# Encoder layer with modulated gated feed-forwards, windowed attention and convolution

A Trainium2 kernel in Tile, and a series of changes to it. Each change is traced through the code, then its result is given.

The kernel runs 256 rows of width 2048 through a gated feed-forward, a mixing block of attention and depthwise convolution, and a second gated feed-forward, each with a pre-norm and a gated residual held in `x`. Weights arrive in `raw` chunks on the sync queue, are split into `hi` and `lo` float32r parts by ScalarE and VectorE, and enter three matmuls per block that accumulate in PSUM tiles of tag `mm`. The modulation vectors come from `mod_sum`, which accumulates `w_ada` rows times `cact` on VectorE, and `mod_cols`, which transposes the sums and adds over partitions. Generators called lanes are stepped by `tick()` between matmul chunks, so that modulation, attention and convolution work is traced among the weight groups. Tile supplies the semaphores, and slots shared by tag decide when a buffer can be written again.

## The inputs

The reference program's inputs, by name, type and shape:

~~~text
x: float32 [1, 256, 2048]
c: float32 [1, 2048]
w_ada: float32 [1, 2048, 18432]
b_ada: float32 [1, 18432]
ffn1_pre_g: float32 [1, 2048]
ffn1_w_gate: float32 [1, 2048, 5632]
ffn1_w_up: float32 [1, 2048, 5632]
ffn1_w_down: float32 [1, 5632, 2048]
ffn1_post_g: float32 [1, 2048]
mix_pre_g: float32 [1, 2048]
w_in: float32 [1, 2048, 5120]
conv_w: float32 [1, 31, 1024]
conv_b: float32 [1, 1024]
conv_ln_g: float32 [1, 1024]
conv_ln_b: float32 [1, 1024]
attn_out_g: float32 [1, 1024]
conv_out_g: float32 [1, 1024]
w_out: float32 [1, 2048, 2048]
mix_post_g: float32 [1, 2048]
ffn2_pre_g: float32 [1, 2048]
ffn2_w_gate: float32 [1, 2048, 5632]
ffn2_w_up: float32 [1, 2048, 5632]
ffn2_w_down: float32 [1, 5632, 2048]
ffn2_post_g: float32 [1, 2048]
~~~

## The kernel

This version passes the check below.

~~~python
from contextlib import ExitStack
import numpy as np
import concourse.bass as bass
import concourse.tile as tile
from concourse import mybir
from concourse._compat import with_exitstack
F32 = mybir.dt.float32
F32R = mybir.dt.float32r
AF = mybir.ActivationFunctionType
ALU = mybir.AluOpType
AX = mybir.AxisListType
PSUM = bass.MemoryType.PSUM
P = 128
D = 2048
S = 256
NT = S // P
F = 5632
NK = D // P
BLK = 512
HD = 128
HEADS = 8
HB = 4
AW = 1024
CW = 1024
NCT = CW // P
TAPS = 31
PAD = TAPS // 2
EPS = 1e-6
CH = 2
MW = 1024
HEAD = 4
TAIL = 4
JF = 4
CRATE = 1.8
LRATE = 0.72
MRATE = 0.8
RD = 2
AD = 2
UD = 1
RAW = 7
HILO = 4
SLOT = 4 * (S + 2 * PAD)
STAGES1 = ((0, 4), (4, 8), (8, 12), (12, 16))
STAGES2 = ((0, 4), (4, 10), (10, 16))
@with_exitstack
def encoder_layer(ctx, tc, a, consts, out):
    nc = tc.nc
    keep = ctx.enter_context(tc.tile_pool(name="keep", bufs=1))
    wpool = ctx.enter_context(tc.tile_pool(name="wpool", bufs=HILO))
    mpool = ctx.enter_context(tc.tile_pool(name="mpool", bufs=2))
    work = ctx.enter_context(tc.tile_pool(name="work", bufs=1))
    psum = ctx.enter_context(tc.tile_pool(name="psum", bufs=3 * NT, space=PSUM))
    tpsum = ctx.enter_context(tc.tile_pool(name="tpsum", bufs=2, space=PSUM))
    def f32(t):
        return t.bitcast(F32)
    def tr_ps(name):
        return tpsum.tile([P, 512], F32, tag="tr", name=name)
    def mm_ps(name):
        return [psum.tile([P, BLK], F32, tag="mm", name=f"{name}_t{t}") for t in range(NT)]
    def small(name, n, dt=F32):
        return work.tile([P, n], dt, tag="small", bufs=12, name=name)
    def junk(name):
        return work.tile([P, BLK], F32, tag="junk", name=name)
    lanes = []
    def lane(gen, rate):
        entry = [gen, rate, 0.0]
        lanes.append(entry)
        return entry
    def step(entry):
        try:
            next(entry[0])
        except StopIteration:
            lanes.remove(entry)
    later = []
    def defer(chunks, fn):
        later.append([chunks, fn])
    def tick():
        for entry in list(later):
            entry[0] -= 1
            if entry[0] <= 0:
                later.remove(entry)
                entry[1]()
        for entry in list(lanes):
            entry[2] += entry[1]
            while entry[2] >= 1.0 and entry in lanes:
                entry[2] -= 1.0
                step(entry)
    def drain(entry):
        while entry in lanes:
            step(entry)
    def drain_all():
        for entry in list(lanes):
            drain(entry)
    ident = keep.tile([P, P], F32, name="ident")
    crow = work.tile([NK, P], F32, tag="rows", name="crow")
    nc.scalar.dma_start(crow, a["c"].rearrange("o (j p) -> (o j) p", p=P))
    nc.scalar.dma_start(ident, consts["ident"])
    ones = keep.tile([P, P], F32, name="ones")
    nc.vector.memset(ones, 1.0)
    mhalf = keep.tile([P, 1], F32, name="mhalf")
    nc.vector.memset(mhalf, -0.5)
    cact = keep.tile([P, NK], F32, name="cact")
    ps = tr_ps("ps_c")
    nc.tensor.transpose(ps[:, :NK], crow, ident[:NK, :NK])
    nc.scalar.activation(cact, ps[:, :NK], AF.Silu)
    pcols = {}
    def load_cols(names, i):
        rows = work.tile([P, P], F32, tag="rows", name=f"rows{i}")
        at = 0
        for name in names:
            n = a[name].shape[1] // P
            nc.gpsimd.dma_start(rows[at:at + n, :], a[name].rearrange("o (j p) -> (o j) p", p=P))
            pcols[name] = (at, n, i)
            at += n
        prm = keep.tile([P, sum(a[n].shape[1] for n in names) // P], F32, name=f"prm{i}")
        ps = tr_ps(f"ps_prm{i}")
        nc.tensor.transpose(ps[:, :at], rows[:at, :], ident[:at, :at])
        nc.scalar.copy(prm[:, :at], ps[:, :at])
        pcols[i] = prm
    def pcol(name, j=None):
        o, n, i = pcols[name]
        prm = pcols[i]
        return prm[:, o:o + n] if j is None else prm[:, o + j:o + j + 1]
    x = keep.tile([P, NT, D], F32, name="x")
    w_ada = a["w_ada"]
    b_ada = a["b_ada"]
    def mod_sum(vs, c0, n):
        both = mpool.tile([P, MW], F32, tag="acc", name=f"acc{vs[0]}_{c0}")
        nc.gpsimd.memset(both, 0.0)
        accs = []
        for m, v in enumerate(vs):
            n0 = v * D + c0
            acc = both[:, m * n:(m + 1) * n]
            nc.gpsimd.dma_start(acc[0:1, :], b_ada[0:1, n0:n0 + n])
            accs.append(acc)
        kt = CH * BLK // n
        for j0 in range(0, NK, kt):
            ws = []
            for v in vs:
                n0 = v * D + c0
                raw = wpool.tile([P, CH, BLK], F32, tag="raw", bufs=RAW, name=f"ada{v}_{c0}_{j0}")
                w = raw.rearrange("p a b -> p (a b)").rearrange("p (j n) -> p j n", n=n)
                nc.sync.dma_start(w, w_ada[j0 * P:(j0 + kt) * P, n0:n0 + n].rearrange(
                    "(j p) n -> p j n", p=P))
                ws.append(w)
            for j in range(kt):
                for w, acc in zip(ws, accs):
                    nc.vector.scalar_tensor_tensor(acc, w[:, j, :], cact[:, j0 + j:j0 + j + 1], acc,
                                                   op0=ALU.mult, op1=ALU.add)
            for v in vs:
                yield
        return accs
    def mod_cols(vs, dsts, c0, n):
        accs = yield from mod_sum(vs, c0, n)
        for v, dst, acc in zip(vs, dsts, accs):
            for m in range(0, n, BLK):
                nj = min(BLK, n - m) // P
                ps = tr_ps(f"psc{v}_{c0 + m}")
                for j in range(nj):
                    nc.tensor.transpose(ps[:, j * P:(j + 1) * P], acc[:, m + j * P:m + (j + 1) * P],
                                        ident)
                jk = junk(f"jc{v}_{c0 + m}")
                for j in range(nj):
                    d = (c0 + m) // P + j
                    nc.scalar.activation(jk[:, :P], ps[:, j * P:(j + 1) * P], AF.Copy,
                                         accum_out=dst[:, d:d + 1])
    def affine_tiles(i):
        return (keep.tile([P, NK], F32, name=f"A{i}"), keep.tile([P, NK], F32, name=f"B{i}"))
    def mod_affine(vsh, vsc, gname, A, B, c0, n):
        if 2 * n <= MW:
            yield from mod_cols((vsc, vsh), (A, B), c0, n)
        else:
            yield from mod_cols((vsc,), (A,), c0, n)
            yield from mod_cols((vsh,), (B,), c0, n)
        j0, j1 = c0 // P, (c0 + n) // P
        nc.vector.scalar_tensor_tensor(A[:, j0:j1], A[:, j0:j1], 1.0, pcol(gname)[:, j0:j1],
                                       op0=ALU.add, op1=ALU.mult)
    def mod_gate(v, gname, factor, gc):
        for c0 in range(0, D, MW):
            yield from mod_cols((v,), (gc,), c0, MW)
        nc.vector.scalar_tensor_tensor(gc, gc, factor, pcol(gname), op0=ALU.mult, op1=ALU.mult)
    def gate_tile(gc, i):
        G = [slot(f"a{p}4", [P, NT, BLK], f"G{i}{p}") for p in "hl"]
        for n in range(0, D, BLK):
            ps = tr_ps(f"psg{i}_{n}")
            for j in range(BLK // P):
                g = gc[:, n // P + j:n // P + j + 1]
                nc.tensor.matmul(ps[:, j * P:(j + 1) * P], g.to_broadcast([P, P]), ident,
                                 start=True, stop=True)
            nc.scalar.copy(G[n // MW][:, n % MW // BLK, :], ps)
        return G
    def slot(tag, shape, name, dt=F32):
        n = int(np.prod(shape[1:]))
        t = work.tile([P, SLOT if tag in ("ah5", "al5") else 4 * S], dt, tag=tag, name=name)[:, :n]
        if len(shape) == 3:
            t = t.rearrange("p (a b) -> p a b", b=shape[2])
        elif len(shape) == 4:
            t = t.rearrange("p (a b c) -> p a b c", b=shape[2], c=shape[3])
        return t
    class Parts:
        def __init__(self, base, tag, slots):
            self.base, self.tag, self.hi, self.lo = base, tag, [], []
            for i in slots:
                self.add(i)
        def add(self, i):
            self.put(len(self.hi), f"{self.tag}h{i}", f"{self.tag}l{i}")
        def put(self, n, hi, lo):
            for parts, tag, p in ((self.hi, hi, "h"), (self.lo, lo, "l")):
                parts.extend([None] * (n + 1 - len(parts)))
                parts[n] = slot(tag, [P, 4, S], f"{self.base}{p}{n}", F32R)
        def h(self, k, n=1):
            return self.hi[k // 4][:, k % 4:k % 4 + n, :]
        def l(self, k, n=1):
            return self.lo[k // 4][:, k % 4:k % 4 + n, :]
    def wchunk(w, r0, kt, cols, name):
        raw = wpool.tile([P, CH, BLK], F32, tag="raw", bufs=RAW, name=f"raw_{name}")
        hi = wpool.tile([P, CH, BLK], F32R, tag="hi", name=f"hi_{name}")
        lo = wpool.tile([P, CH, BLK], F32R, tag="lo", name=f"lo_{name}")
        r, h, l = raw[:, :kt, :], hi[:, :kt, :], lo[:, :kt, :]
        n = BLK // len(cols)
        for m, n0 in enumerate(cols):
            nc.sync.dma_start(r[:, :, m * n:(m + 1) * n],
                              w[r0:r0 + kt * P, n0:n0 + n].rearrange("(j p) n -> p j n", p=P))
        nc.scalar.copy(h, r)
        nc.vector.tensor_tensor(l, r, f32(h), op=ALU.subtract)
        return h, l
    class Group:
        def __init__(self, ps, xT, w, k0, nk, n0, name, first=True, last=True, kx=0):
            self.ps, self.xT, self.w, self.k0, self.nk, self.name = ps, xT, w, k0, nk, name
            self.cols = n0 if isinstance(n0, tuple) else (n0,)
            self.first, self.last, self.kx = first, last, kx
            self.chunks = -(-nk // CH)
        def load(self, c):
            kt = min(CH, self.nk - c * CH)
            return wchunk(self.w, (self.k0 + c * CH) * P, kt, self.cols, f"{self.name}_{c}")
        def products(self, c, t, hl):
            ts = slice(t * P, (t + 1) * P)
            o = self.ps[t]
            for j in range(min(CH, self.nk - c * CH)):
                k = c * CH + j
                xh = self.xT.h(self.kx + k)[:, 0, ts]
                xl = self.xT.l(self.kx + k)[:, 0, ts]
                h, l = hl[0][:, j, :], hl[1][:, j, :]
                nc.tensor.matmul(o, xh, h, start=self.first and k == 0, stop=False)
                nc.tensor.matmul(o, xh, l, start=False, stop=False)
                nc.tensor.matmul(o, xl, h, start=False, stop=self.last and k == self.nk - 1)
    def in_step(work):
        hls = [g.load(c) for g, c in work]
        for t in range(NT):
            for (g, c), hl in zip(work, hls):
                g.products(c, t, hl)
        for _ in work:
            tick()
    def group(*args, head=0, tail=0, **kw):
        g = Group(*args, **kw)
        head = min(head, g.chunks - tail)
        mid = range(head, g.chunks - tail)
        for cs in (range(head), *([c] for c in mid), range(g.chunks - tail, g.chunks)):
            in_step([(g, c) for c in cs])
    def square_sum(src, dst, name):
        nc.scalar.activation(junk(name)[:, :src.shape[-1]], src, AF.Square, accum_out=dst)
    def rstd_parts(ssp, n, name, act=False):
        k = ssp.shape[-1]
        ms, r = small(f"s_{name}", 1), small(name, 1)
        if act:
            nc.scalar.activation(junk(f"j_{name}")[:, :k], ssp, AF.Copy, scale=1.0 / n, bias=EPS / k,
                                 accum_out=ms)
        else:
            nc.vector.tensor_reduce(ms, ssp, axis=AX.X, op=ALU.add)
            nc.vector.tensor_scalar(ms, ms, 1.0 / n, EPS, op0=ALU.mult, op1=ALU.add)
        nc.gpsimd.tensor_tensor(r, ms, mhalf, op=ALU.pow)
        return r
    def diag_of(r, name, act=False):
        d = work.tile([P, P], F32, tag="diag", bufs=2, name=name)
        if act:
            nc.scalar.activation(d, ident, AF.Copy, scale=r)
        else:
            nc.vector.tensor_scalar(d, ident, r, None, op0=ALU.mult)
        return d
    def split_to(dst, k, n, src, ts=slice(0, S)):
        hi, lo = dst.h(k, n)[:, :, ts], dst.l(k, n)[:, :, ts]
        nc.scalar.copy(hi, src)
        nc.vector.tensor_tensor(lo, src, f32(hi), op=ALU.subtract)
    def pre_norm(hT, dg, A, B, j0, j1, i, t0=0, t1=NT):
        n = (t1 - t0) * P
        for j in range(j0, j1, 2):
            ps = tr_ps(f"pst{i}_{j}_{t0}")
            hf = work.tile([P, 2, S], F32, tag="hf", bufs=2, name=f"hf{i}_{j}_{t0}")
            h = hf[:, :, :n]
            for jj in range(2):
                o = ps[:, jj * S:jj * S + n]
                for t in range(t0, t1):
                    nc.tensor.matmul(o[:, (t - t0) * P:(t - t0 + 1) * P],
                                     x[:, t, (j + jj) * P:(j + jj + 1) * P], dg[t],
                                     start=True, stop=True)
                nc.scalar.activation(h[:, jj, :], o, AF.Identity,
                                     bias=B[:, j + jj:j + jj + 1], scale=A[:, j + jj:j + jj + 1])
            split_to(hT, j, 2, h, slice(t0 * P, t1 * P))
    def transposed(src, ps, n=2):
        for jj in range(n):
            for t in range(NT):
                nc.tensor.transpose(ps[:, jj * S + t * P:jj * S + (t + 1) * P],
                                    src[:, t, jj * P:(jj + 1) * P], ident)
        return ps.rearrange("p (j s) -> p j s", s=S)
    def post_block(f, ssp, G, t, db):
        square_sum(f[db][:, t, :], ssp[:, t * 4 + db:t * 4 + db + 1], "jp")
        nc.vector.tensor_tensor(f[db][:, t, :], f[db][:, t, :], G[db // 2][:, db % 2, :],
                                op=ALU.mult)
    def f_tiles(i, tags=("fs0", "fs1", "fs2", "fs3")):
        return [slot(tag, [P, NT, BLK], f"f{i}_{db}") for db, tag in enumerate(tags)]
    def post_rstd(ssp, i, t):
        return rstd_parts(ssp[:, t * 4:(t + 1) * 4], D, f"pr{i}_{t}")
    def post_add(f, r, i, t):
        sx = small(f"sx{i}_{t}", 4)
        for db in range(4):
            xs = x[:, t, db * BLK:(db + 1) * BLK]
            nc.vector.scalar_tensor_tensor(xs, f[db][:, t, :], r, xs, op0=ALU.mult, op1=ALU.add)
            square_sum(xs, sx[:, db:db + 1], "jx")
        return diag_of(rstd_parts(sx, D, f"r{i}_{t}"), f"dg{i}_{t}")
    def next_norm(f, ssp, A, B, j1, i):
        hT = Parts(f"h{i}", "h", range(4))
        jh = min(HEAD * CH, j1)
        dg = [post_add(f, post_rstd(ssp, i, 0), i, 0)]
        pre_norm(hT, dg, A, B, 0, JF, i, 0, 1)
        dg.append(post_add(f, post_rstd(ssp, i, 1), i, 1))
        pre_norm(hT, dg, A, B, JF, jh, i, 0, 1)
        pre_norm(hT, dg, A, B, 0, jh, i, 1, 2)
        pre_norm(hT, dg, A, B, jh, j1, i)
        return hT, dg
    def act_out(aT, i, gs, pu, name):
        k0 = 4 * len(aT.hi)
        ac = work.tile([P, NT, BLK], F32, tag="ac", name=f"ac{name}")
        for t in range(NT):
            nc.vector.tensor_tensor(ac[:, t, :], pu[t], gs[:, t, :], op=ALU.mult)
        def turn(q):
            src = transposed(ac[:, :, q * 256:(q + 1) * 256], tr_ps(f"pa{name}_{q}"))
            split_to(aT, k0 + 2 * q, 2, src)
        aT.add(i)
        defer(AD, lambda: turn(0))
        defer(AD + 1, lambda: turn(1))
    def gs_tile(name):
        return work.tile([P, NT, BLK], F32, tag="gs", name=f"gs{name}")
    def ffn_up(aT, slot_i, hT, wg, wu, b, i):
        pg = mm_ps(f"pg{i}_{b}")
        group(pg, hT, wg, 0, NK, b * BLK, f"g{i}_{b}")
        gs = gs_tile(f"{i}_{b}")
        for t in range(NT):
            nc.scalar.activation(gs[:, t, :], pg[t], AF.Silu)
        pu = mm_ps(f"pu{i}_{b}")
        group(pu, hT, wu, 0, NK, b * BLK, f"u{i}_{b}")
        act_out(aT, slot_i, gs, pu, f"{i}_{b}")
    def ffn_down(f, aT, wd, ba, bb, th, G, ssp, i):
        for db in range(4):
            pd = mm_ps(f"pd{i}_{th}_{db}")
            group(pd, aT, wd, ba * 4, (bb - ba) * 4, db * BLK, f"d{i}_{th}_{db}",
                  tail=TAIL if th == 1 and db == 3 else 0)
            for t in range(NT):
                if th == 0:
                    nc.scalar.copy(f[db][:, t, :], pd[t])
                else:
                    nc.vector.tensor_tensor(f[db][:, t, :], pd[t], f[db][:, t, :], op=ALU.add)
                if th == 1:
                    post_block(f, ssp, G, t, db)
    ROUNDS = ((0, 6, (0, 1, 2, 3, 4, 5)), (6, 11, (0, 1, 2, 3, 5)))
    def ffn_start(hT, wg, wu, i, stages, mods_of, norm_of, last_lane, begin=None):
        nb = ROUNDS[0][1]
        aT = Parts(f"a{i}_0", "a", ())
        sums = {}
        for b in range(nb):
            for n, w in enumerate("gu"):
                sums[w, b] = slot(f"a{'hl'[n]}{b}" if b < 4 else f"fs{2 * (b - 4) + n}",
                                  [P, NT, BLK], f"sum{w}{i}_{b}")
        def open_group(w, b, s, ka, kb, ps, first=True, last=True):
            wt = wg if w == "g" else wu
            return Group(ps, hT, wt, ka, kb - ka, b * BLK, f"{w}{i}_{b}_{s}_{ka}", kx=ka,
                         first=first, last=last)
        def run(g):
            for c in range(g.chunks):
                in_step([(g, c)])
        order = [(w, b) for b in range(nb) for w in "gu"]
        for s, (k0, k1) in enumerate(stages):
            begun, ahead = {}, 0
            if s == 0 and begin:
                begun, ahead = begin(open_group, run, order)
            nxt = None
            if s + 1 < len(stages):
                nxt = lane(mods_of(s + 1), 4 * (stages[s + 1][1] - k1) / (nb * (k1 - k0) - 2 - ahead))
            else:
                lane(*last_lane)
            for w, b in order:
                if nxt is not None and (w, b) == order[-1]:
                    drain(nxt)
                    norm_of(s + 1)
                ps, ka = begun.get((w, b), (None, k0))
                if ps is None:
                    ps = mm_ps(f"p{w}{i}_{b}_{s}")
                if ka < k1:
                    run(open_group(w, b, s, ka, k1, ps, first=ka == k0))
                dst = sums[w, b]
                for t in range(NT):
                    if s == 0:
                        nc.scalar.copy(dst[:, t, :], ps[t])
                    else:
                        nc.vector.tensor_tensor(dst[:, t, :], ps[t], dst[:, t, :], op=ALU.add)
                if s + 1 == len(stages):
                    if w == "g":
                        gs = gs_tile(f"{i}_{b}")
                        for t in range(NT):
                            nc.scalar.activation(gs[:, t, :], dst[:, t, :], AF.Silu)
                    else:
                        act_out(aT, ROUNDS[0][2][b], gs, [dst[:, t, :] for t in range(NT)], f"{i}_{b}")
        return aT
    def ffn_rest(hT, aT, wg, wu, wd, gate, i):
        for th, (ba, bb, slots) in enumerate(ROUNDS):
            if th > 0:
                aT = Parts(f"a{i}_{th}", "a", ())
                for b in range(ba, bb):
                    ffn_up(aT, slots[b - ba], hT, wg, wu, b, i)
            else:
                f = f_tiles(i)
                ssp = small(f"ssp{i}", 8)
            G = gate() if th == 1 else None
            ffn_down(f, aT, wd, ba, bb, th, G, ssp, i)
        return f, ssp
    A1, B1 = affine_tiles(1)
    A2, B2 = affine_tiles(2)
    A3, B3 = affine_tiles(3)
    def stage_mods(vsh, vsc, gname, A, B, k0, k1):
        while k0 < k1:
            n = min(BLK // P, k1 - k0)
            yield from mod_affine(vsh, vsc, gname, A, B, k0 * P, n * P)
            k0 += n
    def ffn1_mods(s):
        return stage_mods(0, 1, "ffn1_pre_g", A1, B1, *STAGES1[s])
    def ffn2_mods(s):
        return stage_mods(6, 7, "ffn2_pre_g", A3, B3, *STAGES2[s])
    sx = [small(f"sx0_{t}", 4) for t in range(NT)]
    first = ffn1_mods(0)
    for n in range(4 * STAGES1[0][1]):
        next(first)
        if n % 2 == 1 and n < 8:
            db = n // 2
            for t in range(NT):
                xs = x[:, t, db * BLK:(db + 1) * BLK]
                nc.sync.dma_start(xs, a["x"][t * P:(t + 1) * P, db * BLK:(db + 1) * BLK])
                square_sum(xs, sx[t][:, db:db + 1], "jx")
        if n == 0:
            load_cols(("ffn1_pre_g", "mix_pre_g", "ffn2_pre_g", "ffn1_post_g", "mix_post_g",
                       "ffn2_post_g"), 0)
    dg = [diag_of(rstd_parts(sx[t], D, f"r0_{t}", act=True), f"dg0_{t}", act=True) for t in range(NT)]
    for _ in first:
        pass
    hT = Parts("h1", "h", range(4))
    pre_norm(hT, dg, A1, B1, *STAGES1[0], "1_0")
    def begin2(open_group, run, order):
        gs, k1 = {}, STAGES2[0][1]
        for w, b in order[:2]:
            ps = mm_ps(f"p{w}2_{b}_0")
            gs[w, b] = open_group(w, b, 0, 0, k1, ps)
        in_step([(g, c) for g in gs.values() for c in range(g.chunks)])
        return {k: (g.ps, k1) for k, g in gs.items()}, k1
    load_cols(("conv_b", "conv_ln_g", "conv_ln_b", "attn_out_g", "conv_out_g"), 1)
    g1, g2, g3 = [keep.tile([P, NK], F32, name=f"gc{i}") for i in (1, 2, 3)]
    def later_mods():
        yield from mod_gate(2, "ffn1_post_g", 0.5, g1)
        for c0 in range(0, D, MW):
            yield from mod_affine(3, 4, "mix_pre_g", A2, B2, c0, MW)
        yield from mod_gate(5, "mix_post_g", 1.0, g2)
    aT = ffn_start(hT, a["ffn1_w_gate"], a["ffn1_w_up"], 1, STAGES1, ffn1_mods,
                   lambda s: pre_norm(hT, dg, A1, B1, *STAGES1[s], f"1_{s}"),
                   (later_mods(), LRATE))
    f, ssp = ffn_rest(hT, aT, a["ffn1_w_gate"], a["ffn1_w_up"], a["ffn1_w_down"],
                      lambda: gate_tile(g1, 1), 1)
    drain_all()
    hT, dg = next_norm(f, ssp, A2, B2, NK, 2)
    w_in = a["w_in"]
    cos = work.tile([P, NT, HD // 2], F32, name="cos")
    sin = work.tile([P, NT, 2, HD // 2], F32, name="sin")
    lnc = work.tile([P, NT, S], F32, name="lnc")
    nc.sync.dma_start(cos, consts["cos"].rearrange("(t p) h -> p t h", p=P))
    nc.sync.dma_start(sin, consts["sin"].rearrange("(t p) (r h) -> p t r h", p=P, r=2))
    nc.sync.dma_start(lnc, consts["lnc"].rearrange("(t p) k -> p t k", p=P))
    cw = work.tile([P, NCT, TAPS], F32, name="cw")
    cwr = work.tile([TAPS, CW], F32, tag="gs", name="cwr")
    nc.sync.dma_start(cwr, a["conv_w"])
    for ct in range(NCT):
        ps = tr_ps(f"pcw{ct}")
        nc.tensor.transpose(ps[:, :TAPS], cwr[:, ct * P:(ct + 1) * P], ident[:TAPS, :TAPS])
        nc.scalar.copy(cw[:, ct, :], ps[:, :TAPS])
    UW = S + 2 * PAD
    uT = [slot(f"a{p}5", [P, 4, UW], f"uT{p}") for p in "hl"]
    co = [slot(f"ah{i}", [P, 4, S], f"co{i}") for i in range(2)]
    attn = [slot(f"ah{2 + i}", [P, NT, BLK], f"attn{i}") for i in range(2)]
    for u in uT:
        nc.gpsimd.memset(u[:, :, :PAD], 0.0)
        nc.gpsimd.memset(u[:, :, PAD + S:], 0.0)
    def in_group(o, name, head=0):
        ps = mm_ps(f"p{name}")
        group(ps, hT, w_in, 0, NK, o, name, head=head)
        return ps
    def conv():
        for ct in range(0, NCT, 2):
            for k in range(TAPS):
                for c in (ct, ct + 1):
                    d = co[c // 4][:, c % 4, :]
                    src = uT[c // 4][:, c % 4, k:k + S]
                    w = cw[:, c, k:k + 1]
                    if k == 0:
                        nc.vector.tensor_scalar(d, src, w, pcol("conv_b", c), op0=ALU.mult,
                                                op1=ALU.add)
                    else:
                        nc.vector.scalar_tensor_tensor(d, src, w, d, op0=ALU.mult, op1=ALU.add)
                yield
    def rope_T(pt, name, tag):
        src = [p.rearrange("p (h r e) -> p h r e", h=HB, r=2) for p in pt]
        ra = gs_tile(f"ra_{name}")
        rb = work.tile([P, NT, BLK], F32, tag="ac", name=f"rb_{name}")
        rav = ra.rearrange("p t (h r e) -> p t h r e", h=HB, r=2)
        rbv = rb.rearrange("p t (h r e) -> p t h r e", h=HB, r=2)
        c = [cos[:, t, None, None, :].to_broadcast([P, HB, 2, HD // 2]) for t in range(NT)]
        for t in range(NT):
            nc.vector.tensor_tensor(rav[:, t], src[t], c[t], op=ALU.mult)
            for r in range(2):
                sg = sin[:, t, r, None, :].to_broadcast([P, HB, HD // 2])
                nc.vector.tensor_tensor(rbv[:, t, :, r, :], src[t][:, :, 1 - r, :], sg, op=ALU.mult)
            nc.gpsimd.tensor_tensor(ra[:, t, :], ra[:, t, :], rb[:, t, :], op=ALU.add)
        T = slot(tag, [P, HB, S], f"T{name}")
        def turn(q):
            pst = transposed(ra[:, :, q * 256:(q + 1) * 256], tr_ps(f"prt_{name}_{q}"))
            nc.scalar.copy(T[:, 2 * q:2 * q + 2, :], pst)
        defer(RD, lambda: turn(0))
        defer(RD + 1, lambda: turn(1))
        return T
    scale = HD ** -0.5
    v_of = {}
    sa = small("sa", 4)
    def attention(hb, qT, kT):
        eTs = [slot(f"al{2 + i}", [P, 2, NT, S], f"eT{hb}_{i}") for i in range(2)]
        sms, zs = {}, {}
        def scores(h):
            pss = tr_ps(f"pss{hb}_{h}")
            for t in range(NT):
                nc.tensor.matmul(pss[:, t * S:(t + 1) * S], qT[:, h, t * P:(t + 1) * P], kT[:, h, :],
                                 start=True, stop=True)
            sm = work.tile([P, NT, S], F32, tag="hf", bufs=2, name=f"sm{hb}_{h}")
            nc.vector.scalar_tensor_tensor(sm, pss.rearrange("p (t k) -> p t k", k=S), scale, lnc,
                                           op0=ALU.mult, op1=ALU.add)
            nmx = small(f"nmx{hb}_{h}", NT)
            nc.vector.tensor_reduce(nmx, sm, axis=AX.X, op=ALU.max, negate=True)
            z = work.tile([P, NT], F32, tag="z", bufs=5, name=f"z{hb}_{h}")
            for t in range(NT):
                nc.scalar.activation(sm[:, t, :], sm[:, t, :], AF.Exp, bias=nmx[:, t:t + 1], scale=1.0,
                                     accum_out=z[:, t:t + 1])
            nc.vector.reciprocal(z, z)
            sms[h], zs[h] = sm, z
        def turn(h):
            pse = tr_ps(f"pse{hb}_{h}")
            for kt in range(NT):
                for t in range(NT):
                    nc.tensor.transpose(pse[:, kt * S + t * P:kt * S + (t + 1) * P],
                                        sms[h][:, t, kt * P:(kt + 1) * P], ident)
            nc.scalar.copy(eTs[h // 2][:, h % 2], pse.rearrange("p (k s) -> p k s", s=S))
        def output(h):
            eT, v = eTs[h // 2][:, h % 2], v_of[hb]
            pso = tr_ps(f"pso{hb}_{h}")
            for t in range(NT):
                for kt in range(NT):
                    nc.tensor.matmul(pso[:, t * HD:(t + 1) * HD], eT[:, kt, t * P:(t + 1) * P],
                                     v[:, kt, h * HD:(h + 1) * HD], start=(kt == 0), stop=(kt == NT - 1))
            for t in range(NT):
                nc.scalar.activation(attn[hb][:, t, h * HD:(h + 1) * HD], pso[:, t * HD:(t + 1) * HD],
                                     AF.Copy, scale=zs[h][:, t:t + 1])
        for _ in range(RD + 1):
            yield
        for n in range(HB + 1):
            if n < HB:
                scores(n)
                yield
            if n > 0:
                turn(n - 1)
                yield
        while hb not in v_of:
            yield
        for h in range(HB):
            output(h)
            yield
        for t in range(NT):
            square_sum(attn[hb][:, t, :], sa[:, t * 2 + hb:t * 2 + hb + 1], "ja")
    mT = Parts("m", "h", ())
    def attn_parts(hb, hi, lo):
        mT.put(hb, hi, lo)
        for q in range(2):
            k = hb * 4 + 2 * q
            src = transposed(attn[hb][:, :, q * 256:(q + 1) * 256], tr_ps(f"pma{k}"))
            h = work.tile([P, 2, S], F32, tag="hf", bufs=2, name=f"hfm_{k}")
            for jj in range(2):
                nc.scalar.activation(h[:, jj, :], src[:, jj, :], AF.Copy,
                                     scale=pcol("attn_out_g", k + jj))
            split_to(mT, k, 2, h)
            yield
    def heads(hb):
        qT = rope_T(in_group(hb * BLK, f"q{hb}"), f"q{hb}", f"fs{2 * hb}")
        kT = rope_T(in_group(AW + hb * BLK, f"k{hb}"), f"k{hb}", f"fs{2 * hb + 1}")
        def chain():
            yield from attention(hb, qT, kT)
            yield
            yield from attn_parts(hb, *(("fs0", "fs1") if hb == 0 else ("hh1", "hl1")))
        att = chain()
        if hb == 1:
            att = lane(att, 1.0)
        pv = in_group(2 * AW + hb * BLK, f"v{hb}")
        v = slot(f"al{hb}", [P, NT, BLK], f"v{hb}")
        for t in range(NT):
            nc.scalar.copy(v[:, t, :], pv[t])
        v_of[hb] = v
        return att
    def chan_sum(src, name):
        ps = tr_ps(name)
        for ct in range(NCT):
            nc.tensor.matmul(ps[:, :S], ones, src(ct), start=(ct == 0), stop=(ct == NCT - 1))
        return ps[:, :S]
    def co_at(ct):
        return co[ct // 4][:, ct % 4, :]
    def rstd_cols(ps, n, name):
        rep = work.tile([P, S], F32, tag="ln", name=f"rep{name}")
        nc.scalar.activation(rep, ps, AF.Copy, scale=1.0 / n, bias=EPS)
        yield
        pt = tr_ps(f"pt{name}")
        for t in range(NT):
            nc.tensor.transpose(pt[:, t * P:(t + 1) * P], rep[:, t * P:(t + 1) * P], ident)
        r = small(f"rc{name}", NT)
        nc.vector.tensor_copy(r, pt.rearrange("p (t s) -> p t s", s=P)[:, :NT, 0])
        nc.gpsimd.tensor_tensor(r, r, mhalf.to_broadcast([P, NT]), op=ALU.pow)
        return r
    def layer_norm():
        sqt = [slot(f"a{p}5", [P, 4, S], f"sq{p}") for p in "hl"]
        def sq(ct):
            return sqt[ct // 4][:, ct % 4, :]
        mu = work.tile([P, S], F32, tag="ln", name="mu")
        nc.scalar.activation(mu, chan_sum(co_at, "psmu"), AF.Copy, scale=1.0 / CW)
        yield
        for ct in range(NCT):
            nc.vector.tensor_tensor(co_at(ct), co_at(ct), mu, op=ALU.subtract)
            nc.scalar.activation(sq(ct), co_at(ct), AF.Square)
            if ct % 4 == 3:
                yield
        yield
        rl = yield from rstd_cols(chan_sum(sq, "psvar"), CW, "l")
        yield
        ps = tr_ps("psrl")
        for t in range(NT):
            nc.tensor.matmul(ps[:, t * P:(t + 1) * P], rl[:, t:t + 1].to_broadcast([P, P]), ident,
                             start=True, stop=True)
        rlr = work.tile([P, S], F32, tag="ln", name="rlr")
        nc.scalar.copy(rlr, ps[:, :S])
        yield
        for ct in range(NCT):
            c = co_at(ct)
            nc.vector.tensor_tensor(c, c, rlr, op=ALU.mult)
            nc.scalar.activation(c, c, AF.Silu, bias=pcol("conv_ln_b", ct),
                                 scale=pcol("conv_ln_g", ct))
            if ct % 2 == 1:
                yield
        for ct in range(0, NCT, 2):
            if ct % 4 == 0:
                mT.put(2 + ct // 4, f"hh{2 + ct // 4}", f"hl{2 + ct // 4}")
            h = work.tile([P, 2, S], F32, tag="hf", bufs=2, name=f"hfc_{ct}")
            for jj in range(2):
                nc.scalar.activation(sq(ct + jj), co_at(ct + jj), AF.Square)
                nc.vector.tensor_scalar(h[:, jj, :], co_at(ct + jj), pcol("conv_out_g", ct + jj), None,
                                        op0=ALU.mult)
            split_to(mT, 8 + ct, 2, h)
            yield
        rc["conv"] = yield from rstd_cols(chan_sum(sq, "pscr"), CW, "c")
    def conv_chain():
        yield from conv()
        conv_entry[1] = 1.0
        while 1 not in v_of:
            yield
        yield from layer_norm()
    rc = {}
    QC = BLK // 2
    conv_entry = None
    for g in range(CW // QC):
        ps = in_group((3 * AW + g * QC, 3 * AW + CW + g * QC), f"c{g}", head=HEAD if g == 0 else 0)
        gs = gs_tile(f"c{g}")
        ac = work.tile([P, NT, BLK], F32, tag="ac", name=f"cac{g}")
        for t in range(NT):
            nc.scalar.activation(gs[:, t, :QC], ps[t][:, QC:], AF.Sigmoid)
            nc.vector.tensor_tensor(ac[:, t, :QC], ps[t][:, :QC], gs[:, t, :QC], op=ALU.mult)
        def turn(g=g, ac=ac):
            nonlocal conv_entry
            src = transposed(ac[:, :, :QC], tr_ps(f"pcu{g}"))
            c = 2 * (g % 2)
            nc.scalar.copy(uT[g // 2][:, c:c + 2, PAD:PAD + S], src)
            if g == 0:
                conv_entry = lane(conv_chain(), CRATE)
        defer(UD, turn)
    G2 = gate_tile(g2, 2)
    att0 = lane(heads(0), 1.0)
    att1 = heads(1)
    drain(att0)
    att1[1] = 1.4
    mods = lane(ffn2_mods(0), MRATE)
    f = f_tiles("m", ("fs2", "fs3", "al0", "al1"))
    ssp = small("sspm", 8)
    w_out = a["w_out"]
    pos = [mm_ps(f"po{db}") for db in range(3)]
    for db in range(3):
        group(pos[db], mT, w_out, 0, 4, db * BLK, f"oa{db}", last=False)
    drain(att1)
    ra = [rstd_parts(sa[:, t * 2:t * 2 + 2], AW, f"ra{t}") for t in range(NT)]
    for db in range(4):
        if db < 3:
            po = pos[db]
            group(po, mT, w_out, 4, 4, db * BLK, f"ob{db}", first=False, kx=4)
        else:
            po = mm_ps("po3")
            group(po, mT, w_out, 0, 8, db * BLK, "oa3")
        for t in range(NT):
            nc.scalar.activation(f[db][:, t, :], po[t], AF.Copy, scale=ra[t])
    drain(conv_entry)
    drain(mods)
    r2 = rc["conv"]
    for db in range(4):
        po = mm_ps(f"pc{db}")
        group(po, mT, w_out, 8, 8, db * BLK, f"oc{db}", kx=8, tail=TAIL if db == 3 else 0)
        for t in range(NT):
            nc.vector.scalar_tensor_tensor(f[db][:, t, :], po[t], r2[:, t:t + 1],
                                           f[db][:, t, :], op0=ALU.mult, op1=ALU.add)
            post_block(f, ssp, G2, t, db)
    hT, dg = next_norm(f, ssp, A3, B3, STAGES2[0][1], 3)
    aT = ffn_start(hT, a["ffn2_w_gate"], a["ffn2_w_up"], 2, STAGES2, ffn2_mods,
                   lambda s: pre_norm(hT, dg, A3, B3, *STAGES2[s], f"3_{s}"),
                   (mod_gate(8, "ffn2_post_g", 0.5, g3), 0.3), begin2)
    f, ssp = ffn_rest(hT, aT, a["ffn2_w_gate"], a["ffn2_w_up"], a["ffn2_w_down"],
                      lambda: gate_tile(g3, 3), 2)
    for t in range(NT):
        r = post_rstd(ssp, 4, t)
        for db in range(4):
            s = slice(db * BLK, (db + 1) * BLK)
            o = f[db][:, t, :]
            nc.vector.scalar_tensor_tensor(o, o, r, x[:, t, s], op0=ALU.mult, op1=ALU.add)
            nc.sync.dma_start(out[t * P:(t + 1) * P, s], o)
def _constants():
    half = HD // 2
    inv = np.float32(10000.0) ** (-np.arange(half, dtype=np.float32) / np.float32(half))
    ang = np.arange(S, dtype=np.float32)[:, None] * inv.astype(np.float32)[None, :]
    ang = ang.astype(np.float64)
    i = np.arange(S)[:, None]
    j = np.arange(S)[None, :]
    count = np.zeros((S, S), np.int64)
    for window, dilation in ((128, 1), (512, 4), (2048, 16)):
        n = window // (2 * dilation)
        count += ((i - j) % dilation == 0) & (np.abs(i - j) // dilation <= n)
    lnc = np.where(count > 0, np.log(np.maximum(count, 1)), -1e30)
    return {
        "ident": np.eye(P, dtype=np.float32),
        "cos": np.cos(ang).astype(np.float32),
        "sin": np.concatenate([-np.sin(ang), np.sin(ang)], axis=1).astype(np.float32),
        "lnc": lnc.astype(np.float32),
    }
_LAYERED = ("w_ada", "ffn1_w_gate", "ffn1_w_up", "ffn1_w_down", "w_in", "conv_w", "w_out",
            "ffn2_w_gate", "ffn2_w_up", "ffn2_w_down", "x")
_INS = ("x", "c", "w_ada", "b_ada", "ffn1_pre_g", "ffn1_w_gate", "ffn1_w_up", "ffn1_w_down",
        "ffn1_post_g", "mix_pre_g", "w_in", "conv_w", "conv_b", "conv_ln_g", "conv_ln_b",
        "attn_out_g", "conv_out_g", "w_out", "mix_post_g", "ffn2_pre_g", "ffn2_w_gate",
        "ffn2_w_up", "ffn2_w_down", "ffn2_post_g")
def kernel(**inputs):
    import concourse.bacc as _bacc
    from concourse.bass_utils import run_bass_kernel_spmd as _run
    nc = _bacc.Bacc("TRN2", target_bir_lowering=False, num_devices=1)
    arrays, a, consts = {}, {}, {}
    for name in _INS:
        v = np.ascontiguousarray(inputs[name])
        if name in _LAYERED:
            v = v.reshape(v.shape[1:])
        arrays[f"in_{name}"] = v
        a[name] = nc.dram_tensor(f"in_{name}", v.shape, mybir.dt.from_np(v.dtype),
                                 kind="ExternalInput").ap()
    for name, v in _constants().items():
        arrays[f"const_{name}"] = v
        consts[name] = nc.dram_tensor(f"const_{name}", v.shape, mybir.dt.from_np(v.dtype),
                                      kind="ExternalInput").ap()
    out = nc.dram_tensor("out", (S, D), F32, kind="ExternalOutput").ap()
    with tile.TileContext(nc) as tc:
        encoder_layer(tc, a, consts, out)
    r = _run(nc, [arrays], core_ids=[0])
    return r.results[0]["out"].reshape(1, S, D)
~~~

## The check

Each version is built for the chip and then run in the instruction-level simulator with its race detector on. The run must end, and the outputs must be finite and agree with the reference within bounds. A version can fail by a data race (a PSUM bank conflict among them), a semaphore race, a deadlock, NaN or inf, wrong values, a read of memory that it has not written, or a refusal by the build. The simulator fills memory that was never written with NaN and refuses most reads of bytes that still belong to an earlier tile. Tile gives a tile its slot at its first write; tiles of one tag take their slots in the order in which the code first writes them, while other ready work may be reordered; a deadlock over slots is found when the kernel is built.

## Change 1, to the kernel above

~~~diff
--- before.py
+++ after.py
@@ -40,7 +40,7 @@
 RAW = 7
 HILO = 4
 SLOT = 4 * (S + 2 * PAD)
-STAGES1 = ((0, 4), (4, 8), (8, 12), (12, 16))
+STAGES1 = ((0, 2), (2, 4), (4, 8), (8, 12), (12, 16))
 STAGES2 = ((0, 4), (4, 10), (10, 16))
 @with_exitstack
 def encoder_layer(ctx, tc, a, consts, out):
@@ -105,7 +105,7 @@
     nc.scalar.activation(cact, ps[:, :NK], AF.Silu)
     pcols = {}
     def load_cols(names, i):
-        rows = work.tile([P, P], F32, tag="rows", name=f"rows{i}")
+        rows = work.tile([P, P], F32, tag="rows", bufs=3, name=f"rows{i}")
         at = 0
         for name in names:
             n = a[name].shape[1] // P
@@ -123,16 +123,17 @@
         return prm[:, o:o + n] if j is None else prm[:, o + j:o + j + 1]
     x = keep.tile([P, NT, D], F32, name="x")
     w_ada = a["w_ada"]
-    b_ada = a["b_ada"]
+    nb = a["b_ada"].shape[1] // P
+    bcol = keep.tile([P, nb], F32, name="bcol")
+    def load_bias(j0, j1):
+        rows = work.tile([P, P], F32, tag="rows", bufs=3, name=f"brows{j0}")
+        nc.scalar.dma_start(rows[:j1 - j0, :], a["b_ada"].rearrange("o (j p) -> (o j) p", p=P)[j0:j1, :])
+        ps = tr_ps(f"ps_b{j0}")
+        nc.tensor.transpose(ps[:, :j1 - j0], rows[:j1 - j0, :], ident[:j1 - j0, :j1 - j0])
+        nc.scalar.copy(bcol[:, j0:j1], ps[:, :j1 - j0])
     def mod_sum(vs, c0, n):
         both = mpool.tile([P, MW], F32, tag="acc", name=f"acc{vs[0]}_{c0}")
-        nc.gpsimd.memset(both, 0.0)
-        accs = []
-        for m, v in enumerate(vs):
-            n0 = v * D + c0
-            acc = both[:, m * n:(m + 1) * n]
-            nc.gpsimd.dma_start(acc[0:1, :], b_ada[0:1, n0:n0 + n])
-            accs.append(acc)
+        accs = [both[:, m * n:(m + 1) * n] for m in range(len(vs))]
         kt = CH * BLK // n
         for j0 in range(0, NK, kt):
             ws = []
@@ -144,9 +145,13 @@
                     "(j p) n -> p j n", p=P))
                 ws.append(w)
             for j in range(kt):
+                ck = cact[:, j0 + j:j0 + j + 1]
                 for w, acc in zip(ws, accs):
-                    nc.vector.scalar_tensor_tensor(acc, w[:, j, :], cact[:, j0 + j:j0 + j + 1], acc,
-                                                   op0=ALU.mult, op1=ALU.add)
+                    if j0 + j == 0:
+                        nc.vector.tensor_scalar(acc, w[:, j, :], ck, None, op0=ALU.mult)
+                    else:
+                        nc.vector.scalar_tensor_tensor(acc, w[:, j, :], ck, acc, op0=ALU.mult,
+                                                       op1=ALU.add)
             for v in vs:
                 yield
         return accs
@@ -164,6 +169,9 @@
                     d = (c0 + m) // P + j
                     nc.scalar.activation(jk[:, :P], ps[:, j * P:(j + 1) * P], AF.Copy,
                                          accum_out=dst[:, d:d + 1])
+            d0, d1 = c0 // P, (c0 + n) // P
+            nc.vector.tensor_tensor(dst[:, d0:d1], dst[:, d0:d1],
+                                    bcol[:, v * NK + d0:v * NK + d1], op=ALU.add)
     def affine_tiles(i):
         return (keep.tile([P, NK], F32, name=f"A{i}"), keep.tile([P, NK], F32, name=f"B{i}"))
     def mod_affine(vsh, vsc, gname, A, B, c0, n):
@@ -445,6 +453,7 @@
                 nc.sync.dma_start(xs, a["x"][t * P:(t + 1) * P, db * BLK:(db + 1) * BLK])
                 square_sum(xs, sx[t][:, db:db + 1], "jx")
         if n == 0:
+            load_bias(0, P)
             load_cols(("ffn1_pre_g", "mix_pre_g", "ffn2_pre_g", "ffn1_post_g", "mix_post_g",
                        "ffn2_post_g"), 0)
     dg = [diag_of(rstd_parts(sx[t], D, f"r0_{t}", act=True), f"dg0_{t}", act=True) for t in range(NT)]
@@ -460,6 +469,7 @@
         in_step([(g, c) for g in gs.values() for c in range(g.chunks)])
         return {k: (g.ps, k1) for k, g in gs.items()}, k1
     load_cols(("conv_b", "conv_ln_g", "conv_ln_b", "attn_out_g", "conv_out_g"), 1)
+    load_bias(P, nb)
     g1, g2, g3 = [keep.tile([P, NK], F32, name=f"gc{i}") for i in (1, 2, 3)]
     def later_mods():
         yield from mod_gate(2, "ffn1_post_g", 0.5, g1)
~~~

The change splits the first stage of STAGES1 in two, adds the bias from a transposed bcol after the column sums, and starts each acc with a multiply instead of a memset. Two things are to be checked: whether the bufs counts given for tag "rows" by crow, load_cols and load_bias are consistent, and whether every acc and bcol column is written before it is read.

`crow = work.tile([NK, P], F32, tag="rows", name="crow")` states no count, so it takes the `bufs=1` of the `work` pool. It is the first tile of its tag. `load_cols` and `load_bias` both ask the same pool for tag "rows" with `bufs=3`. Tiles of one tag share one set of slots, so the tag can carry only one count.

In the opening loop, `next(first)` at n = 0 traces tiles of tags `acc` and `raw`, whose counts agree wherever they are made. Then `load_bias(0, P)` makes its `rows` tile, asking three slots of a tag that `crow` fixed at one, and the build stops at that line. `load_cols` holds the same disagreement but is called one statement later.

The data itself is in order. At `j0 + j == 0` the `tensor_scalar` writes all n columns of each acc before the first `scalar_tensor_tensor` reads them. The two `load_bias` calls would cover bcol columns 0 to 127 and 128 to `nb - 1` ahead of the adds. The build stops before either call has written a column.

Verdict: the build refuses it.

Result: the version was refused by the build.

~~~text
AssertionError: In a pool, same tags must have the same bufs, align_bytes and offset, but bufs 3 != 1 or align_bytes 32 != 32 or offset None != None for rows
  line 797, in kernel: encoder_layer(tc, a, consts, out)
  line 456, in encoder_layer: load_bias(0, P)
  line 129, in load_bias: rows = work.tile([P, P], F32, tag="rows", bufs=3, name=f"brows{j0}")
~~~

## Change 2, to the kernel above

~~~diff
--- before.py
+++ after.py
@@ -51,6 +51,7 @@
     work = ctx.enter_context(tc.tile_pool(name="work", bufs=1))
     psum = ctx.enter_context(tc.tile_pool(name="psum", bufs=3 * NT, space=PSUM))
     tpsum = ctx.enter_context(tc.tile_pool(name="tpsum", bufs=2, space=PSUM))
+    dram = ctx.enter_context(tc.tile_pool(name="dram", bufs=1, space=bass.MemoryType.DRAM))
     def f32(t):
         return t.bitcast(F32)
     def tr_ps(name):
@@ -145,8 +146,9 @@
                 ws.append(w)
             for j in range(kt):
                 for w, acc in zip(ws, accs):
-                    nc.vector.scalar_tensor_tensor(acc, w[:, j, :], cact[:, j0 + j:j0 + j + 1], acc,
-                                                   op0=ALU.mult, op1=ALU.add)
+                    tc.keep_in_program_order(nc.vector.scalar_tensor_tensor(
+                        acc, w[:, j, :], cact[:, j0 + j:j0 + j + 1], acc,
+                        op0=ALU.mult, op1=ALU.add))
             for v in vs:
                 yield
         return accs
~~~

The change opens a DRAM pool named dram, from which no tile is taken, and wraps each accumulating scalar_tensor_tensor of mod_sum in tc.keep_in_program_order. Two things are to be checked: whether the order fixed for these instructions can always be met with the slots of raw and acc, and whether the dram pool can be opened and closed without a tile.

Each wrapped instruction reads one `raw` tile, one column of `cact` and its own `acc`. The raw loads, the memset and bias load of acc, and the preceding instruction on that acc all stand earlier in the code. In one loop pass `mod_sum` takes at most two `raw` tiles and reads them at once, and `wchunk` reads its tile right after loading it. So in code order a `raw` slot is free long before the seventh further tile needs it.

For `acc` there are two slots. One modulation generator is active at a time: `for _ in first:`, `drain(nxt)`, `drain_all()` and `drain(mods)` each end one before the next starts. The transposes in `mod_cols` finish an acc before the next `both` is made. The pinned order is therefore the code's own order, and every wait in it points backwards, so no circle can form.

The pool `dram` is entered through `ctx.enter_context` like the others. With no tile it has no tag, no slot and no release to wait for, so it opens and closes empty.

Verdict: it passes the check.

Result: the version passed the check.

## Change 3, to the kernel above

~~~diff
--- before.py
+++ after.py
@@ -40,7 +40,7 @@
 RAW = 7
 HILO = 4
 SLOT = 4 * (S + 2 * PAD)
-STAGES1 = ((0, 4), (4, 8), (8, 12), (12, 16))
+STAGES1 = ((0, 2), (2, 4), (4, 8), (8, 12), (12, 16))
 STAGES2 = ((0, 4), (4, 10), (10, 16))
 @with_exitstack
 def encoder_layer(ctx, tc, a, consts, out):
@@ -92,7 +92,7 @@
         for entry in list(lanes):
             drain(entry)
     ident = keep.tile([P, P], F32, name="ident")
-    crow = work.tile([NK, P], F32, tag="rows", name="crow")
+    crow = work.tile([NK, P], F32, tag="rows", bufs=3, name="crow")
     nc.scalar.dma_start(crow, a["c"].rearrange("o (j p) -> (o j) p", p=P))
     nc.scalar.dma_start(ident, consts["ident"])
     ones = keep.tile([P, P], F32, name="ones")
@@ -105,7 +105,7 @@
     nc.scalar.activation(cact, ps[:, :NK], AF.Silu)
     pcols = {}
     def load_cols(names, i):
-        rows = work.tile([P, P], F32, tag="rows", name=f"rows{i}")
+        rows = work.tile([P, P], F32, tag="rows", bufs=3, name=f"rows{i}")
         at = 0
         for name in names:
             n = a[name].shape[1] // P
@@ -123,16 +123,17 @@
         return prm[:, o:o + n] if j is None else prm[:, o + j:o + j + 1]
     x = keep.tile([P, NT, D], F32, name="x")
     w_ada = a["w_ada"]
-    b_ada = a["b_ada"]
+    nb = a["b_ada"].shape[1] // P
+    bcol = keep.tile([P, nb], F32, name="bcol")
+    def load_bias(j0, j1):
+        rows = work.tile([P, P], F32, tag="rows", bufs=3, name=f"brows{j0}")
+        nc.scalar.dma_start(rows[:j1 - j0, :], a["b_ada"].rearrange("o (j p) -> (o j) p", p=P)[j0:j1, :])
+        ps = tr_ps(f"ps_b{j0}")
+        nc.tensor.transpose(ps[:, :j1 - j0], rows[:j1 - j0, :], ident[:j1 - j0, :j1 - j0])
+        nc.scalar.copy(bcol[:, j0:j1], ps[:, :j1 - j0])
     def mod_sum(vs, c0, n):
         both = mpool.tile([P, MW], F32, tag="acc", name=f"acc{vs[0]}_{c0}")
-        nc.gpsimd.memset(both, 0.0)
-        accs = []
-        for m, v in enumerate(vs):
-            n0 = v * D + c0
-            acc = both[:, m * n:(m + 1) * n]
-            nc.gpsimd.dma_start(acc[0:1, :], b_ada[0:1, n0:n0 + n])
-            accs.append(acc)
+        accs = [both[:, m * n:(m + 1) * n] for m in range(len(vs))]
         kt = CH * BLK // n
         for j0 in range(0, NK, kt):
             ws = []
@@ -144,9 +145,13 @@
                     "(j p) n -> p j n", p=P))
                 ws.append(w)
             for j in range(kt):
+                ck = cact[:, j0 + j:j0 + j + 1]
                 for w, acc in zip(ws, accs):
-                    nc.vector.scalar_tensor_tensor(acc, w[:, j, :], cact[:, j0 + j:j0 + j + 1], acc,
-                                                   op0=ALU.mult, op1=ALU.add)
+                    if j0 + j == 0:
+                        nc.vector.tensor_scalar(acc, w[:, j, :], ck, None, op0=ALU.mult)
+                    else:
+                        nc.vector.scalar_tensor_tensor(acc, w[:, j, :], ck, acc, op0=ALU.mult,
+                                                       op1=ALU.add)
             for v in vs:
                 yield
         return accs
@@ -164,6 +169,9 @@
                     d = (c0 + m) // P + j
                     nc.scalar.activation(jk[:, :P], ps[:, j * P:(j + 1) * P], AF.Copy,
                                          accum_out=dst[:, d:d + 1])
+            d0, d1 = c0 // P, (c0 + n) // P
+            nc.vector.tensor_tensor(dst[:, d0:d1], dst[:, d0:d1],
+                                    bcol[:, v * NK + d0:v * NK + d1], op=ALU.add)
     def affine_tiles(i):
         return (keep.tile([P, NK], F32, name=f"A{i}"), keep.tile([P, NK], F32, name=f"B{i}"))
     def mod_affine(vsh, vsc, gname, A, B, c0, n):
@@ -445,6 +453,7 @@
                 nc.sync.dma_start(xs, a["x"][t * P:(t + 1) * P, db * BLK:(db + 1) * BLK])
                 square_sum(xs, sx[t][:, db:db + 1], "jx")
         if n == 0:
+            load_bias(0, P)
             load_cols(("ffn1_pre_g", "mix_pre_g", "ffn2_pre_g", "ffn1_post_g", "mix_post_g",
                        "ffn2_post_g"), 0)
     dg = [diag_of(rstd_parts(sx[t], D, f"r0_{t}", act=True), f"dg0_{t}", act=True) for t in range(NT)]
@@ -460,6 +469,7 @@
         in_step([(g, c) for g in gs.values() for c in range(g.chunks)])
         return {k: (g.ps, k1) for k, g in gs.items()}, k1
     load_cols(("conv_b", "conv_ln_g", "conv_ln_b", "attn_out_g", "conv_out_g"), 1)
+    load_bias(P, nb)
     g1, g2, g3 = [keep.tile([P, NK], F32, name=f"gc{i}") for i in (1, 2, 3)]
     def later_mods():
         yield from mod_gate(2, "ffn1_post_g", 0.5, g1)
~~~

The change splits the first stage of STAGES1, adds the bias from bcol after the column sums, starts each acc with a multiply, and gives tag "rows" bufs=3 throughout. Two things are to be checked: whether the opening loop over next(first) matches the yields of the shorter stage and still loads all of x, and whether every acc and bcol column is written before it is read.

`STAGES1[0]` is (0, 2), so the opening loop makes 4 × 2 = 8 calls of `next(first)`. `stage_mods` takes n = 2 blocks, 256 columns, and `mod_affine` passes both vectors to one `mod_cols`. There kt = 1024 // 256 = 4, giving four passes over NK = 16 with two yields each: 8 yields for 8 calls. The loads of `x` run at n = 1, 3, 5 and 7, which are db 0 to 3 for both row tiles, so all of `x` arrives.

At `j0 + j == 0` the `tensor_scalar` writes all n columns of each acc, 256 here, and only later blocks read acc back. `load_bias(0, P)` at n = 0 fills bcol columns 0 to 127, which serve v = 0 to 7 at 16 columns each. The adds in `mod_cols` come after the last yield, hence after that call. The vector v = 8 uses columns 128 to 143, which `load_bias(P, nb)` fills before `ffn_start` is first called.

Row 16·v + j of the bias becomes column 16·v + j of bcol, so element j·128 + p of vector v meets `dst[p, j]`.

Verdict: it passes the check.

Result: the version passed the check.

## Change 4, on top of change 2

~~~diff
--- before.py
+++ after.py
@@ -183,13 +183,15 @@
         nc.vector.scalar_tensor_tensor(gc, gc, factor, pcol(gname), op0=ALU.mult, op1=ALU.mult)
     def gate_tile(gc, i):
         G = [slot(f"a{p}4", [P, NT, BLK], f"G{i}{p}") for p in "hl"]
-        for n in range(0, D, BLK):
-            ps = tr_ps(f"psg{i}_{n}")
-            for j in range(BLK // P):
-                g = gc[:, n // P + j:n // P + j + 1]
-                nc.tensor.matmul(ps[:, j * P:(j + 1) * P], g.to_broadcast([P, P]), ident,
-                                 start=True, stop=True)
-            nc.scalar.copy(G[n // MW][:, n % MW // BLK, :], ps)
+        ps = tr_ps(f"psg{i}")
+        nc.tensor.transpose(ps[:NK, :P], gc, ident)
+        rows = work.tile([P, P], F32, tag="rows", name=f"grow{i}")
+        nc.scalar.copy(rows[:NK, :], ps[:NK, :P])
+        line = dram.tile([1, D], F32, name=f"gline{i}")
+        nc.gpsimd.dma_start(line.rearrange("o (j p) -> (o j) p", p=P), rows[:NK, :])
+        for m, g in enumerate(G):
+            nc.gpsimd.dma_start(g.rearrange("p a b -> p (a b)"),
+                                line[0:1, m * MW:(m + 1) * MW].to_broadcast([P, MW]))
         return G
     def slot(tag, shape, name, dt=F32):
         n = int(np.prod(shape[1:]))
~~~

The change makes gate_tile transpose gc once, store the rows to a DRAM line, and fill G by two broadcast loads instead of by broadcast matmuls. Two things are to be checked: whether both loads of line wait for its store to land and find gc in column order, and whether the DMA writes into G wait until the earlier tiles of ah4 and al4 are released.

`mod_gate` leaves element j·128 + p of the gate at `gc[p, j]`. The transpose puts it at `ps[j, p]`, `rows[j, p]` carries it, and the view `"o (j p) -> (o j) p"` stores it at position j·128 + p of `line`. Load m brings positions m·1024 to m·1024 + 1023 to every partition, and `post_block` reads `G[db // 2][:, db % 2, :]`, which is column block db. The Trainium skill's page "DMA: Bandwidth & Descriptors" says that one queue does not order two DMAs, but a completion semaphore does, and that a source may repeat. `line` is a pool tile, so each load carries a tracked dependence on the store and waits for its full completion.

Tags `ah4` and `al4` each hold 1024 floats, exactly one of the two tiles of G. In each feed-forward their earlier tiles are slot 4 of round 0, last read by `ffn_down` at th = 0. `gate()` runs at th = 1, and round 1 uses slots 0, 1, 2, 3 and 5. For the mixing gate the earlier tiles are G of the first feed-forward, whose last readers are its `post_block` calls. A slot passes on only after all those accessors, so the DMA writes wait for them.

Verdict: it passes the check.

Result: the version passed the check.

## Change 5, on top of change 3

~~~diff
--- before.py
+++ after.py
@@ -40,7 +40,7 @@
 RAW = 7
 HILO = 4
 SLOT = 4 * (S + 2 * PAD)
-STAGES1 = ((0, 2), (2, 4), (4, 8), (8, 12), (12, 16))
+STAGES1 = ((0, 4), (4, 8), (8, 12), (12, 16))
 STAGES2 = ((0, 4), (4, 10), (10, 16))
 @with_exitstack
 def encoder_layer(ctx, tc, a, consts, out):
~~~

The change returns STAGES1 to four stages of four blocks each, leaving the bcol bias, the multiply that starts acc, and the three "rows" slots in place. Two things are to be checked: whether the opening loop takes no more steps than ffn1_mods(0) yields while loading all of x, and whether load_bias has written the bcol columns that each mod_cols adds.

`STAGES1[0]` is (0, 4), so the opening loop makes 16 calls of `next(first)`. `stage_mods` forms one piece of four blocks, n = 512 columns, and `2 * n <= MW` holds, so both vectors share one `mod_cols`. There kt = 1024 // 512 = 2, giving 8 passes with two yields each: 16 yields for 16 calls. The condition `n % 2 == 1 and n < 8` loads `x` at n = 1, 3, 5 and 7, which are db 0 to 3 for both row tiles.

The first `mod_cols` adds bcol columns 16 to 19 for v = 1 and 0 to 3 for v = 0. Those adds follow its sixteenth yield, in `for _ in first:`, while `load_bias(0, P)` was called at n = 0 and wrote columns 0 to 127. That range serves v = 0 to 7 in every later stage and gate. Columns 128 to 143, for v = 8, come from `load_bias(P, nb)`, which stands before `ffn_start` and so before `mod_gate(8, ...)`. The writes and the adds touch the same tile, so each add waits for its columns.

Verdict: it passes the check.

Result: the version passed the check.

## Change 6, to the kernel above

~~~diff
--- before.py
+++ after.py
@@ -123,16 +123,17 @@
         return prm[:, o:o + n] if j is None else prm[:, o + j:o + j + 1]
     x = keep.tile([P, NT, D], F32, name="x")
     w_ada = a["w_ada"]
-    b_ada = a["b_ada"]
+    nb = a["b_ada"].shape[1] // P
+    bcol = keep.tile([P, nb], F32, name="bcol")
+    def load_bias(j0, j1):
+        rows = work.tile([P, P], F32, tag="rows", bufs=3, name=f"brows{j0}")
+        nc.scalar.dma_start(rows[:j1 - j0, :], a["b_ada"].rearrange("o (j p) -> (o j) p", p=P)[j0:j1, :])
+        ps = tr_ps(f"ps_b{j0}")
+        nc.tensor.transpose(ps[:, :j1 - j0], rows[:j1 - j0, :], ident[:j1 - j0, :j1 - j0])
+        nc.scalar.copy(bcol[:, j0:j1], ps[:, :j1 - j0])
     def mod_sum(vs, c0, n):
         both = mpool.tile([P, MW], F32, tag="acc", name=f"acc{vs[0]}_{c0}")
-        nc.gpsimd.memset(both, 0.0)
-        accs = []
-        for m, v in enumerate(vs):
-            n0 = v * D + c0
-            acc = both[:, m * n:(m + 1) * n]
-            nc.gpsimd.dma_start(acc[0:1, :], b_ada[0:1, n0:n0 + n])
-            accs.append(acc)
+        accs = [both[:, m * n:(m + 1) * n] for m in range(len(vs))]
         kt = CH * BLK // n
         for j0 in range(0, NK, kt):
             ws = []
~~~

The change removes the memset and the bias load from mod_sum, and defines bcol and a load_bias function that fills it through a transpose. Two things are to be checked: whether every element of acc is written before the first scalar_tensor_tensor reads it, and whether the values of b_ada still reach the columns that mod_cols produces.

In the new `mod_sum`, `both = mpool.tile(...)` names a buffer without writing it, and `accs` holds slices of it. The next instructions are the loads of `raw` tiles and then `nc.vector.scalar_tensor_tensor(acc, w[:, j, :], ...)` with `op0=ALU.mult, op1=ALU.add`. Its last input is `acc` itself. At j0 = 0 and j = 0 this one instruction is the first to write acc, which gives the tile its slot, and it also reads acc.

The first call comes from `next(first)` at n = 0, with vs = (1, 0), c0 = 0 and n = 512. Its first operation reads columns 0 to 511 of tile `acc1_0`, which hold nothing that the kernel wrote, so the run stops at that read. On the chip the leftover bytes would enter every modulation sum.

There is a second fault. `load_bias` is only defined: the opening loop calls `load_cols` alone, and `mod_cols` builds `dst` from `accum_out` alone, so `b_ada` reaches no column. It would show only in values computed later, after the read of acc.

Verdict: it reads memory that it has not written, or goes out of bounds.

Result: the version read memory that it had not written, or went out of bounds.

~~~text
RuntimeError: Attempt to read data for sbuf tensor acc1_0_95 (id: 20) accessed memory that's uninitialized
~~~
